# A change to a kernel

A Trainium2 kernel in raw Bass. Each change is traced through the code before it is run; then its result is given, and at the end why.

## The inputs

From the reference program:

~~~python
D_MODEL = 1024
BATCH = 1
SEQ = 1024
DEPTH = 2
DEC_BATCH = 8
DEC_SEQ = 8
PAST_LEN = 256
PAGE_SIZE = 128
N_A = DEPTH // 2
N_B = DEPTH - N_A
RET_HEADS = 8
RET_DK = D_MODEL // RET_HEADS
RET_DV = 2 * RET_DK
RET_QK_W = RET_HEADS * RET_DK
RET_V_W = RET_HEADS * RET_DV
RET_IN_W = 2 * RET_QK_W + 2 * RET_V_W
RET_CHUNK = 128
ROPE_BASE = 10000.0
SB_HEADS = 16
SB_DH = D_MODEL // SB_HEADS
SB_W = SB_HEADS * SB_DH
SB_IN_W = 2 * SB_W
SB_QBLOCK = 128
SB_BIAS_INIT = -6.0
EPS = 1e-6
kernel_name = "yoco_retention_stickbreaking_step"
F32 = jnp.float32
_drawn_inputs = setup_inputs
def setup_inputs(seed: int = 0) -> dict:
    key = jax.random.key(seed)
    ks = jax.random.split(key, 24)
    n_pages = PAST_LEN // PAGE_SIZE
    n_used = DEC_BATCH * n_pages
    n_pool = n_used + max(n_used // 4, 1)
    nrm = jax.random.normal
    page_table = jax.random.permutation(ks[0], n_pool)[:n_used].reshape(DEC_BATCH, n_pages).astype(jnp.int32)
    return {
        "x_prompt": nrm(ks[1], (BATCH, SEQ, D_MODEL), F32),
        "x_sample": nrm(ks[2], (DEC_BATCH, DEC_SEQ, D_MODEL), F32),
        "state_ret": 0.1 * nrm(ks[3], (N_A, DEC_BATCH, RET_HEADS, RET_DK, RET_DV), F32),
        "cache_k": nrm(ks[4], (n_pool, PAGE_SIZE, SB_HEADS, SB_DH), F32),
        "cache_v": nrm(ks[5], (n_pool, PAGE_SIZE, SB_HEADS, SB_DH), F32),
        "page_table": page_table,
        "c_prompt": nrm(ks[6], (BATCH, D_MODEL), F32),
        "c_sample": nrm(ks[7], (DEC_BATCH, D_MODEL), F32),
        "ada_w": nrm(ks[8], (DEPTH, D_MODEL, 3 * D_MODEL), F32) * D_MODEL ** -0.5,
        "ada_b": 0.01 * nrm(ks[9], (DEPTH, 3 * D_MODEL), F32),
        "norm_g": 1.0 + 0.05 * nrm(ks[10], (DEPTH, D_MODEL), F32),
        "ret_w_in": nrm(ks[11], (N_A, D_MODEL, RET_IN_W), F32) * D_MODEL ** -0.5,
        "ret_norm_g": 1.0 + 0.05 * nrm(ks[12], (N_A, RET_V_W), F32),
        "ret_w_out": nrm(ks[13], (N_A, RET_V_W, D_MODEL), F32) * RET_V_W ** -0.5,
        "kv_norm_g": 1.0 + 0.05 * nrm(ks[14], (D_MODEL,), F32),
        "w_kv": nrm(ks[15], (D_MODEL, 2 * SB_W), F32) * D_MODEL ** -0.5,
        "sb_q_g": 1.0 + 0.05 * nrm(ks[16], (N_B, SB_DH), F32),
        "sb_k_g": 1.0 + 0.05 * nrm(ks[17], (SB_DH,), F32),
        "sb_w_in": nrm(ks[18], (N_B, D_MODEL, SB_IN_W), F32) * D_MODEL ** -0.5,
        "sb_w_out": nrm(ks[19], (N_B, SB_W, D_MODEL), F32) * SB_W ** -0.5,
        "sb_bias": SB_BIAS_INIT + 0.5 * nrm(ks[20], (N_B, SB_HEADS), F32),
    }
def setup_inputs(seed=0):
    import zlib
    import numpy as np
    out = dict(_drawn_inputs(seed))
    spreads = {}
    factors = {'ret_norm_g': 2.675, 'sb_q_g': 42.999, 'sb_bias': 5.026}
    for name, (base, spread) in spreads.items():
        noise = np.random.default_rng([zlib.crc32(name.encode()), seed]).standard_normal(out[name].shape)
        drawn = base * np.exp(spread * noise) if base else spread * noise
        out[name] = __import__('jax').numpy.asarray(drawn.astype(out[name].dtype))
    for name, factor in factors.items():
        out[name] = (out[name] * factor).astype(out[name].dtype)
    return out
~~~

## The kernel

This version passes the check below. Parts that the changes do not touch are left out, as marked.

~~~python
import math
from contextlib import ExitStack
import concourse.bass as bass
from concourse import mybir
from concourse.alu_op_type import AluOpType as ALU
ACT = mybir.ActivationFunctionType
AX = mybir.AxisListType
F32 = mybir.dt.float32
F32R = mybir.dt.float32r
I32 = mybir.dt.int32
P = 128
D = 1024
KD = D // P
SEQ = 1024
NPT = SEQ // P
NT = NPT + 1
DB, DS = 8, 8
NS = DB * DS
NC = 1 + DB
# ... lines 20 to 22 left out
H = 8
DK, DV = 128, 256
# ... lines 25 to 29 left out
def semaphores(nc, ctx, prefix):
    made = []
    def sem(name):
        made.append(nc.alloc_semaphore(f"{prefix}_{name}"))
        return made[-1]
# ... lines 35 to 39 left out
def rows(t):
    return P if t < NPT else NS
class Count:
# ... lines 43 to 53 left out
    def leave(self, turns):
        assert self.n == self.per, (self.n, self.per)
        self.base, self.n, self.turn = self.base + turns * self.per, 0, None
def build_program(nc, t_in, t_out):
    ctx = ExitStack()
    with ctx:
        persist = Persistent(nc, ctx, t_in)
        banks = ExitStack()
        at = nc.sbuf_base
        with ExitStack() as layer:
            h = Modulated(nc, layer)
            head = HeadWeights(nc, layer)
            opening(nc, t_in, persist, h, head)
            first = FirstWeights(nc, "ro", t_in["ret_w_out"][0], H * DV // P)
            ahead = RetainedAhead(nc, at, banks.enter_context(nc.psum_tensor("rt_acc", [P, 2, NB], F32)), first)
            retention_heads(nc, t_in, t_out, persist, h, head, first, ahead)
        late = ExitStack()
        late_sem = semaphores(nc, late, "pa")
        with ExitStack() as middle:
            pairs = PairBuffers(nc)
# ... lines 74 to 83 stand in the diff
        attention(nc, t_in, t_out, persist, proj, first, sa, held, pairs, kq_stored, late, late_sem)
        output(nc, t_in, t_out, persist, first, sa, held)
class Persistent:
    def __init__(self, nc, ctx, t_in):
        def sb(name, shape, dt=F32):
            return ctx.enter_context(nc.sbuf_tensor(name, shape, dt))
        self.ident = sb("ident", [P, P])
        self.gain = sb("gain", [P, 3, KD, NC])
        self.shift = sb("shift", [P, 3, KD, NC])
        self.gate = sb("gate", [NC, 2, D])
# ... lines 94 to 99 left out
        self.retained = nc.dram_tensor("retained", (H * DV, NT * P), F32, kind="Internal").ap()
        self.q_rows = nc.dram_tensor("q_rows", (NT * P, D), F32, kind="Internal").ap()
        self.g_cols = nc.dram_tensor("g_cols", (D, NT * P), F32, kind="Internal").ap()
        self.x_mid = nc.dram_tensor("x_mid", (NT * P, D), F32, kind="Internal").ap()
        self.gates = nc.dram_tensor("gates", (2, NC, D), F32, kind="Internal").ap()
        self.attended = nc.dram_tensor("attended", (D, NT * P), F32, kind="Internal").ap()
class Modulated:
    def __init__(self, nc, ctx):
        self.hi = ctx.enter_context(nc.sbuf_tensor("rt_h_hi", [P, KD, SEQ + 2 * NS], F32R))
        self.lo, self.raw = overlaid(nc, ctx, "rt_h_lo", "rt_h_raw", [P, KD, SEQ])
        self.raw_s = ctx.enter_context(nc.sbuf_tensor("rt_h_raw_s", [P, KD, NS], F32))
class HeadWeights:
# ... lines 112 to 123 left out
    def load(self, sp, t_in, h):
        w_in = t_in["ret_w_in"][0].rearrange("(k p) n -> p k n", p=P)
        sp.dma_start(self.w_raw[:, :, 0:DK], w_in[:, :, bass.ds(h * DK, DK)]).then_inc(self.loaded, 16)
        sp.dma_start(self.w_raw[:, :, DK:2 * DK], w_in[:, :, bass.ds(h * DK + H * DK, DK)]).then_inc(self.loaded, 16)
        sp.dma_start(self.w_raw[:, :, 2 * DK:self.QKV], w_in[:, :, bass.ds(h * DV + 2 * H * DK, DV)]).then_inc(self.loaded, 16)
def opening(nc, t_in, ps, h, head):
    ctx = ExitStack()
    with ctx:
        def sb(name, shape, dt=F32):
            return ctx.enter_context(nc.sbuf_tensor(f"op_{name}", shape, dt))
        sem = semaphores(nc, ctx, "op")
# ... lines 135 to 146 left out
        squares = sb("squares", [P, D])
        small = sb("small", [P, 3, NT])
        ss, root, rstd = small[:, 0], small[:, 1], small[:, 2]
        xn = sb("xn", [P, 2, D])
        x_ring = sb("x_ring", [P, XR, D])
        assert nc.sbuf_base <= head.at + 2 * KD * DV * 4
        def bank(name, n=1):
            return ctx.enter_context(nc.psum_tensor(f"op_{name}", [P, n, NB], F32))
        tr, acc, tr_c, tr_v, tr_m = bank("tr", 4), bank("acc"), bank("tr_c"), bank("tr_v"), bank("tr_m")
# ... lines 156 to 160 left out
        squared, rooted, inverted, scaled, turned, taken = (sem("squared"), sem("rooted"), sem("inverted"), sem("scaled"),
                                                            sem("turned"), sem("taken"))
        ada_used, added, mod_turned = sem("ada_used"), sem("added"), sem("mod_turned")
# ... lines 164 to 178 left out
        def _(pool):
            def load_tile(t):
                pool.dma_start(x_ring[0:rows(t), t % XR, :], input_rows(t_in, t)).then_inc(x_loaded[t % XR], 16)
# ... lines 182 to 189 left out
            for l in range(2):
                pool.dma_start(ps.gate[:, l, :], t_in["ada_b"][l:l + 1, 2 * D:3 * D].to_broadcast([NC, D])).then_inc(bias_loaded, 16)
# ... lines 192 to 198 left out
        def _(act):
            act.wait_ge(loaded, 96)
            nc.scalar.activation(cond_act[:], cond[:], ACT.Silu).then_inc(act_done, 1)
            for t in range(NT):
# ... lines 203 to 206 left out
                nc.scalar.activation(squares[0:r], x_ring[0:r, t % XR, :], ACT.Square, accum_out=ss[0:r, t:t + 1]).then_inc(squared, 1)
# ... lines 208 to 212 left out
        def _(pe):
# ... lines 214 to 219 left out
            def turn(t):
# ... lines 221 to 227 left out
                last.then_inc(turned, 1)
# ... lines 229 to 241 left out
            pe.wait_ge(added, 1)
# ... lines 243 to 246 left out
        def _(dve):
# ... lines 248 to 255 left out
            def scale(t):
                r = rows(t)
# ... lines 258 to 260 left out
                if t >= 2:
                    dve.wait_ge(turned, t - 1)
                nc.vector.tensor_scalar(xn[0:r, t % 2, :], x_ring[0:r, t % XR, :], rstd[0:r, t:t + 1], None, ALU.mult).then_inc(scaled, 1)
            def take(t):
                r = rows(t)
                dve.wait_ge(turned, t + 1)
                for n in range(2):
                    src = tr[:, 2 * (t % 2) + n, :].rearrange("p (k c) -> p k c", c=P)[:, :, 0:r]
                    dst = h.raw[:, 4 * n:4 * n + 4, t * P:t * P + r] if t < NPT else h.raw_s[:, 4 * n:4 * n + 4, :]
                    nc.vector.tensor_copy(dst, src).then_inc(taken, 1)
            def vectors():
# ... lines 272 to 275 left out
                nc.vector.tensor_copy(ps.gain[:, 1, :, :], vec_t[:, 2 * KD:3 * KD].unsqueeze(2).to_broadcast([P, KD, NC]))
# ... lines 277 to 285 left out
            nc.vector.tensor_tensor(mod[:], acc[:, 0, :], bias[:], ALU.add).then_inc(added, 1)
            dve.wait_ge(mod_turned, 1)
            m = tr_m[:, 0, :].rearrange("p (k c r) -> p c k r", k=4, c=CGS)[:, :, :, 0:NC]
            def by_half(buf):
                return buf.rearrange("p (c k) r -> p c k r", c=2)
            nc.vector.tensor_copy(by_half(ps.shift[:, 0]), m[:, 0:2])
# ... lines 292 to 311 stand in the diff
            xn_free(act, n, t)
            if q >= 2:
                act.wait_ge(turned, q - 1)
            nc.scalar.activation(xn[0:rows(t), q % 2, :], x(t), ACT.Copy, scale=rstd[0:rows(t), t:t + 1]).then_inc(scaled, 1)
        if n == 0 and s in unrated:
            r, done = rows(s), unrated.index(s)
            if done:
                act.wait_ge(squared, done)
            nc.scalar.activation(squares[0:r], x(s), ACT.Square, accum_out=ss[0:r, s:s + 1]).then_inc(squared, 1)
            act.wait_ge(squared, done + 1)
            nc.scalar.activation(root[0:r, s:s + 1], ss[0:r, s:s + 1], ACT.Sqrt, scale=1.0 / D,
                                 bias=ps.eps[0:r]).then_inc(rooted, 1)
# ... lines 324 to 339 stand in the diff
    def dve_slot(dve, n, s):
# ... lines 341 to 358 stand in the diff
                nc.vector.tensor_tensor(cols, cols, ps.shift[:, sets[n], :, 1:NC].unsqueeze(3).to_broadcast(each),
                                        ALU.add).then_inc(full_ready, 1)
        if n == 0 and s in unrated:
            dve.wait_ge(rooted, unrated.index(s) + 1)
            nc.vector.reciprocal(rstd[0:rows(s), s:s + 1], root[0:rows(s), s:s + 1]).then_inc(inverted, 1)
    def rest_slot(engine, n, s):
        t = s - 3
        if here(n, t):
            q = order(n, t)
            engine.wait_ge(h_hi_s, q + 1)
            engine.tensor_tensor(proj.lo(t), full[:, q % 2, :, 0:rows(t)], proj.hi(t).bitcast(F32), ALU.subtract).then_inc(h_lo_s, 1)
    return act_slot, pe_slot, dve_slot, rest_slot, scaled, h_lo_s
def product(nc, dst, h_hi, h_lo, w_hi, w_lo, t, before=None):
    for k in range(KD):
# ... lines 373 to 379 left out
        else:
            nc.tensor.matmul(dst, h_hi[:, k, SEQ:SEQ + 2 * NS], w_hi[:, k, :], start=k == 0, stop=False)
            last = nc.tensor.matmul(dst, h_hi[:, k, SEQ:SEQ + 2 * NS], w_lo[:, k, :], start=False, stop=k == KD - 1)
# ... lines 383 to 403 left out
def retention_heads(nc, t_in, t_out, ps, h_in, w_of, first, ahead):
    ctx = ExitStack()
    with ctx:
        def sb(name, shape, dt=F32):
            return ctx.enter_context(nc.sbuf_tensor(f"rt_{name}", shape, dt))
        sem = semaphores(nc, ctx, "rt")
# ... lines 410 to 420 left out
        squares = sb("squares", [P, DV])
# ... lines 422 to 452 left out
        def bank(name, n=1):
            return ctx.enter_context(nc.psum_tensor(f"rt_{name}", [P, n, NB], F32))
        acc, acc_g = ahead.acc, bank("acc_g", 2)
        tr, sc, out, st = bank("tr"), bank("sc"), bank("out"), bank("st")
        consts = sem("consts")
# ... lines 458 to 460 left out
        taken, taken_g, rotated, turned = sem("taken"), sem("taken_g"), sem("rotated"), sem("turned")
        turned_out, scored, masked, attended = sem("turned_out"), sem("scored"), sem("masked"), sem("attended")
        o_taken, state_ready, new_ready = sem("o_taken"), sem("state_ready"), sem("new_ready")
        rooted, inverted, rated, stored, cleared = sem("rooted"), sem("inverted"), sem("rated"), sem("stored"), sem("cleared")
# ... lines 465 to 468 left out
        gates_stored, gates_loaded = sem("gates_stored"), sem("gates_loaded")
        k_own_s, storing, joined = sem("k_own_s"), sem("storing"), sem("joined")
        merged, merged_g, next_loaded = sem("merged"), sem("merged_g"), sem("next_loaded")
        h_full, h_hi_s, h_lo_s = sem("h_full"), sem("h_hi"), sem("h_lo")
# ... lines 473 to 494 left out
        def _(sp):
            sp.dma_start(cos[:], t_in["rope_cos"]).then_inc(consts, 16)
            sp.dma_start(sin[:], t_in["rope_sin"]).then_inc(consts, 16)
            sp.dma_start(tables[:], t_in["decays"]).then_inc(consts, 16)
            sp.dma_start(causal[:], t_in["causal"]).then_inc(consts, 16)
            sp.dma_start(own_rows[:], t_in["own_rows"]).then_inc(consts, 16)
# ... lines 501 to 518 left out
            for t in range(2):
                sp.dma_start(ahead.a_raw[:, t, 0:ahead.own, :], done[:, :, t * P:(t + 1) * P]).then_inc(ahead_loaded, 16)
            sp.wait_ge(gate_added, H + 1)
            sp.dma_start(ps.gates[0], ps.gate[:, 0, :]).then_inc(gates_stored, 16)
            kept = ps.retained[(H - 1) * DV:H * DV, :].rearrange("(u p) c -> p u c", p=P)
            for n, cols in ((2, slice(0, NB)), (3, slice(SEQ, SEQ + NS)), (5, slice(NB, SEQ))):
                sp.wait_ge(o_out, (H - 1) * TURNS + (n + 1))
                sp.dma_start(kept[:, :, cols], o_t[:, :, cols]).then_inc(last_stored, 16)
                if n == 2:
                    sp.wait_ge(gates_stored, 16)
                    load_gates(sp, ps.gates[0], ahead.gate_p, ahead.gate_s, gates_loaded)
            sp.wait_ge(last_stored, 48)
            sp.wait_ge(gates_loaded, 16 * (DB + 1))
        @block.gpsimd
        def _(pool):
# ... lines 534 to 536 left out
            def store_states(h):
                pool.wait_ge(state_ready, after(h, NPT - 1))
                pool.sem_inc(storing, 1)
                pool.dma_start(t_out["st_prompt"][0, 0][bass.ds(h, 1)].rearrange("o k e -> (o k) e"), state[:]).then_inc(stored, 16)
# ... lines 541 to 548 left out
            with pool.Fori(0, H - 1) as h:
                store_states(h)
                kept = ps.retained[bass.ds(h * DV, DV), :].rearrange("(u p) c -> p u c", p=P)
                pool.wait_ge(o_out, h * TURNS + 4)
                pool.sem_inc(storing, 1)
                pool.dma_start(kept[:, :, SEQ:SEQ + NS], o_t[:, :, SEQ:SEQ + NS]).then_inc(stored, 16)
                pool.wait_ge(o_out, (h + 1) * TURNS + 1)
                pool.dma_start(kept[:, :, 0:SEQ], o_t[:, :, 0:SEQ]).then_inc(stored, 16)
# ... lines 557 to 560 left out
        def _(pe):
# ... lines 562 to 565 left out
            def turn(h, t):
# ... lines 567 to 572 left out
                last.then_inc(turned, 1)
# ... lines 574 to 610 left out
            def gates(i, ks):
# ... lines 612 to 637 left out
            def turn_o(h, n):
# ... lines 639 to 643 left out
                for t in range(2 * m, min(2 * m + 2, NT)):
                    pe.wait_ge(rated, after(h, t))
# ... lines 646 to 649 left out
            def head(h, first=False):
                pe.wait_ge(new_ready, h + CR)
                for t in range(NT):
                    later_steps(h, t)
                    pe.wait_ge(taken, freed(h, t, 2))
                    if t == NPT:
                        pe.wait_ge(h_lo_s, H_READY)
                    def before(k, t=t):
                        if t == 0 and k % 2 == 0:
                            pe.wait_ge(w_lo_s, h * 4 + (k // 2 + 1))
                        if t < NPT and t % 2 == 0:
                            pe.wait_ge(h_lo_s, (t // 2) * KD + k + 1)
# ... lines 662 to 691 left out
            pe.wait_ge(next_loaded, 16)
# ... lines 693 to 809 left out
        def _(dve):
# ... lines 811 to 836 left out
            def gate_part(h):
                dve.wait_ge(gate_made, h + 2)
                for c in range(4):
                    gate = ps.gate[:, 0, c * DV:(c + 1) * DV]
# ... lines 841 to 922 left out
            def take_turned(h, n):
# ... lines 924 to 930 left out
                for u in range(2):
                    gain = ps.ret_g[:, bass.ds(h * 2 + u, 1)]
# ... lines 933 to 1001 left out
            dve.wait_ge(consts, 80)
# ... lines 1003 to 1009 left out
    def __init__(self, u, heads, c0, n, first, last, b=None):
        self.u, self.heads, self.c0, self.n, self.first, self.last, self.b = u, heads, c0, n, first, last, b
# ... lines 1012 to 1042 left out
        self.kept = at
# ... lines 1044 to 1079 left out
        src = rows_of[:, 4 * half:4 * half + 4, pair * 2 * DH:(pair + 1) * 2 * DH].rearrange("p t (h d) -> p t h d", h=2)
# ... lines 1081 to 1107 left out
def attention(nc, t_in, t_out, ps, proj, first, sa, held, pairs, kq_stored, ctx, sem):
    with ctx:
        def sb(name, shape, dt=F32):
            return ctx.enter_context(nc.sbuf_tensor(f"pa_{name}", shape, dt))
# ... lines 1112 to 1146 left out
        sb("pairs", [P, (pairs.end - pairs.at) // 4])
# ... lines 1148 to 1160 left out
        def bank(name, n=1):
            return ctx.enter_context(nc.psum_tensor(f"pa_{name}", [P, n, NB], F32))
# ... lines 1163 to 1175 left out
        pages_s, inputs_s, next_loaded = sem("pages_s"), sem("inputs_s"), sem("next_loaded")
# ... lines 1177 to 1234 left out
        def kq_landed(engine):
            for n, count in enumerate(KQ_STORES):
                engine.wait_ge(kq_stored[n], 16 * count)
# ... lines 1238 to 1244 left out
        def _(sp):
# ... lines 1246 to 1260 left out
            def load_g(pair):
# ... lines 1262 to 1266 left out
                sp.dma_start(g_t[:, pair % 2, :], ps.g_cols[pair * P:(pair + 1) * P, 0:SEQ]).then_inc(loaded["g"][pair % 2], 16)
                if pair:
                    load_q(2 * pair + 1)
            def load_samples():
                sp.dma_start(sa.pages[:], t_in["page_table"].rearrange("b (o n) -> o (b n)", o=1)).then_inc(pages_s, 16)
                for n, src in enumerate((ps.q_rows[SEQ:SEQ + NS, :], t_out["k_sample"].rearrange("b i h d -> (b i) (h d)"),
                                         t_out["v_sample"].rearrange("b i h d -> (b i) (h d)"))):
# ... lines 1274 to 1300 left out
            turned_at = {max(p for p in page_slots if page_slots[p][0] == b) + 1: b for b in range(DB)}
            for p in range(NPC):
                at = pieces[p]
                if p in turned_at and turned_at[p] + RING < DB:
# ... lines 1305 to 1314 left out
                if p == HALF + 10:
                    for n in range(2):
                        sp.wait_ge(g_stored[n], 16 * len(range(n, NT, 2)))
                    sp.dma_start(sa.g_t[:], ps.g_cols[:, SEQ:SEQ + NS].rearrange("(k p) c -> p k c", p=P)).then_inc(gates_loaded, 16)
                for b in range(RING, DB):
# ... lines 1320 to 1328 stand in the diff
            for t in range(held.FIRST, NPT):
                sp.dma_start(held.raw[:, t - held.FIRST], rest[:, :, t * P:(t + 1) * P]).then_inc(ahead_loaded, 16)
            sp.wait_ge(ahead_loaded, 16 * (NPT - held.FIRST))
            sp.wait_ge(rows_loaded, 16 * (DB + 1))
        @block.gpsimd
        def _(pool):
            def store_gates(t):
# ... lines 1336 to 1339 left out
                else:
                    dst = half[:, SEQ:SEQ + NS].rearrange("(d p) c -> p d c", p=P)
                    src = gates_s.rearrange("p (d c) -> p d c", d=4)
                pool.dma_start(dst, src).then_inc(g_stored[t % 2], 16)
            def store(pair):
                pool.wait_ge(gated, pair + 1)
                pool.dma_start(ps.attended[pair * P:(pair + 1) * P, 0:SEQ], g_t[:, pair % 2, :]).then_inc(stored[pair % 2], 16)
# ... lines 1347 to 1358 left out
        def _(pe):
# ... lines 1360 to 1552 left out
            pe.wait_ge(next_loaded, 16)
# ... lines 1554 to 1569 left out
        def _(act):
            def split_k(head):
# ... lines 1572 to 1575 left out
                nc.scalar.copy(k_parts[:, hh, :, 0, :], src[:, :, hh, :]).then_inc(k_hi_s, 1)
            def take_k(head, part):
                act.wait_ge(k_turned, k_at(head, part) + 1)
                nc.scalar.copy(k_t[:, head // 2 % 2, head % 2, part * NB:(part + 1) * NB], kq[:, 0, :]).then_inc(k_taken, 1)
            def take_q(g):
# ... lines 1581 to 1583 left out
                nc.scalar.copy(q_hi[:, g % 2].rearrange("p h n c -> p (h n c)"), kq[:, 0, :]).then_inc(q_hi_s, 1)
# ... lines 1585 to 1625 left out
            def take_pages(b, q):
# ... lines 1627 to 1629 left out
                nc.scalar.copy(sa.k_t[:, b % 2, 2 * q:2 * q + 2, 0:PAST], kq[:, 0, :].rearrange("p (k c) -> p k c", k=2)).then_inc(sk_taken, 1)
# ... lines 1631 to 1669 left out
            def split_a(t):
                nc.scalar.copy(held.hi(t)[:, 0:held.LOADED], held.raw[:, t - held.FIRST])
                nc.scalar.copy(held.hi(t)[:, held.LOADED], held.own_raw[:, t * P:(t + 1) * P]).then_inc(a_hi_s, 1)
# ... lines 1673 to 1675 left out
            act.wait_ge(next_loaded, 16)
            for n in range(2):
                act.wait_ge(g_stored[n], 16 * len(range(n, NT, 2)))
            for k in range(KD):
                nc.scalar.copy(held.w_hi[:, k, :], first.raw[:, k, :]).then_inc(wo_hi_s, 1)
            split_a(held.FIRST + 2)
        @block.vector
        def _(dve):
# ... lines 1684 to 1762 left out
            def gate(u):
# ... lines 1764 to 1826 left out
            rest_a(held.FIRST + 1)
            for k in range(KD):
                dve.wait_ge(wo_hi_s, k + 1)
                dve.wait_ge(first_made, k + 1)
# ... lines 1831 to 1837 stand in the diff
            return ctx.enter_context(nc.sbuf_tensor(f"ro_{name}", shape, dt))
        sem = semaphores(nc, ctx, "ro")
        KT = first.KT
        NH = D // NB
        AHEAD = ahead.AHEAD
# ... lines 1843 to 1846 left out
        w_hi, a_hi, a_lo, a_raw = ahead.w_hi, ahead.a_hi, ahead.a_lo, ahead.a_raw
        assert nc.sbuf_base <= ahead.w_at, (nc.sbuf_base, ahead.w_at)
        sb("ahead", [P, (ahead.end - nc.sbuf_base) // 4])
        assert nc.sbuf_base >= ahead.end - 4
        second_lo, second_raw = overlaid(nc, ctx, "ro_w_lo1", "ro_w_raw1", [P, KT, NB])
        w_lo, w_raw = [first.lo, second_lo], [first.raw, second_raw]
        gate_p, gate_s = ahead.gate_p, ahead.gate_s
        scaled = sb("scaled", [P, 2, NB])
        xn = sb("xn", [P, D])
        full = sb("full", [P, KD, P])
# ... lines 1857 to 1862 left out
        made, scaled_s, half_added, added = sem("made"), sem("scaled_s"), sem("half_added"), sem("added")
        kq_loaded, squared, rooted, inverted = sem("kq_loaded"), sem("squared"), sem("rooted"), sem("inverted")
        normed, turned, full_ready, h_hi_s, h_lo_s = sem("normed"), sem("turned"), sem("full_ready"), sem("h_hi_s"), sem("h_lo_s")
        block = ctx.enter_context(nc.Block(no_gpsimd_drain=True))
        SECOND = [0, 1, 2, 3, 4, 5, NPT, 6, 7]
        steps = [(0, t) for t in range(NT)] + [(1, t) for t in SECOND]
        EARLY = proj.EARLY
        norm_at = {2 + 2 * t: t for t in range(EARLY)}
        ss, root, rstd = rated[:, 0], rated[:, 1], rated[:, 2]
# ... lines 1872 to 1875 left out
        def bank(s):
            return ahead.acc[:, s % AR, :] if s % AR < 2 else later[:, s % AR - 2, :]
        @block.sync
        def _(sp):
            def load_a(s):
                t = steps[s][1]
                if s > 2:
                    sp.wait_ge(made, s - 2)
                sp.dma_start(a_raw[:, s % 2, :, 0:rows(t)], retained[:, :, t * P:t * P + rows(t)]).then_inc(a_loaded[s % 2], 16)
            def load_x(n):
                cols = slice(n * NB, (n + 1) * NB)
                sp.dma_start(x[:, 0:NPT, cols], t_in["x_prompt"][0].rearrange("(t p) d -> p t d", p=P)[:, :, cols]).then_inc(x_loaded[n], 16)
# ... lines 1888 to 1895 stand in the diff
                        src = first.w.rearrange("(k p) n -> p k n", p=P)[:, part, NB:2 * NB]
                        sp.dma_start(w_raw[1][:, part, :], src).then_inc(w_loaded[q], 16)
                if s == 4:
# ... lines 1899 to 1904 stand in the diff
            def turn(t):
                pe.wait_ge(normed, t + 1)
                if t:
                    pe.wait_ge(full_ready, t)
                for k in range(KD):
                    last = nc.tensor.transpose(turned_x[:, k, :], xn[:, k * P:(k + 1) * P], ps.ident[:])
                last.then_inc(turned, 1)
            for s, (n, t) in enumerate(steps):
                if s == 0:
                    continue
                if s >= AR:
                    pe.wait_ge(added, s - AR + 1)
# ... lines 1917 to 1931 left out
        def _(act):
            def rate(i):
                t, r = SECOND[i], rows(SECOND[i])
                act.wait_ge(added, NT + i + 1)
# ... lines 1936 to 1938 left out
                if earlier:
                    act.wait_ge(turned, earlier)
                nc.scalar.activation(xn[0:r], x[0:r, t, :], ACT.Square, accum_out=ss[0:r, t:t + 1]).then_inc(squared, 1)
                act.wait_ge(squared, i + 1)
                nc.scalar.activation(root[0:r, t:t + 1], ss[0:r, t:t + 1], ACT.Sqrt, scale=1.0 / D, bias=ps.eps[0:r]).then_inc(rooted, 1)
            def norm(t):
                act.wait_ge(inverted, t + 1)
                nc.scalar.activation(xn[:], x[:, t, :], ACT.Copy, scale=rstd[:, t:t + 1]).then_inc(normed, 1)
            def split_h(t):
                act.wait_ge(full_ready, t + 1)
                nc.scalar.copy(proj.hi(t), full[:]).then_inc(h_hi_s, 1)
            def split_a(s, q):
                r, ks = rows(steps[s][1]), slice(KH * q, KH * (q + 1))
                act.wait_ge(a_loaded[s % 2], 16 * ((s - 2) // 2 + 1))
                nc.scalar.copy(a_hi[:, s % 2, ks, 0:r], a_raw[:, s % 2, ks, 0:r]).then_inc(a_hi_s, 1)
            def split_w(n, k):
                act.wait_ge(w_loaded[k // KH], 16)
                nc.scalar.copy(w_hi[:, slot(n, k), :], w_raw[n][:, k, :]).then_inc(hi_s, 1)
# ... lines 1957 to 1977 left out
        def _(dve):
# ... lines 1979 to 1992 left out
            def fill(t):
                dve.wait_ge(turned, t + 1)
                if t:
                    dve.wait_ge(h_lo_s, t)
                for k in range(KD):
                    last = nc.vector.tensor_scalar(full[:, k, :], turned_x[:, k, :], ps.gain[:, 1, k, 0:1], ps.shift[:, 1, k, 0:1],
                                                   ALU.mult, ALU.add)
                last.then_inc(full_ready, 1)
            def rest_h(t):
                dve.wait_ge(h_hi_s, t + 1)
                nc.vector.tensor_tensor(proj.lo(t), full[:], proj.hi(t).bitcast(F32), ALU.subtract).then_inc(h_lo_s, 1)
            def add(s):
# ... lines 2005 to 2008 left out
                if s >= 2:
                    dve.wait_ge(added, s if steps[s - 1][1] == NPT else s - 1)
                if t == 0:
                    dve.wait_ge(x_loaded[n], 32)
                if t < NPT:
# ... lines 2014 to 2016 left out
                    nc.vector.tensor_tensor(xs, xs, scaled[:, s % 2, :], ALU.add).then_inc(added, 1)
                    return
                xs = x[0:NS, t, cols]
                dve.wait_ge(added, s)
# ... lines 2021 to 2026 left out
                nc.vector.tensor_tensor(xs, xs, scaled[0:NS, 1, :], ALU.add).then_inc(added, 1)
# ... lines 2028 to 2043 left out
                    rest_h(norm_at[i - 2])
                if i - 1 in norm_at:
                    fill(norm_at[i - 1])
                if 0 <= i - 2 < len(proj.RATED):
                    invert(i - 2)
# ... lines 2049 to 2055 stand in the diff
            return ctx.enter_context(nc.sbuf_tensor(f"kq_{name}", shape, dt))
        sem = semaphores(nc, ctx, "kq")
        def out_rows(name):
            return (t_out[name + "_prompt"][0].rearrange("s h d -> s (h d)"),
                    t_out[name + "_sample"].rearrange("b i h d -> (b i) (h d)"))
        def scratch(ap):
            return ap[0:SEQ, :], ap[SEQ:SEQ + NS, :]
# ... lines 2063 to 2065 left out
        squares = sb("squares", [P, 2, NB])
# ... lines 2067 to 2070 left out
        xn = sb("xn", [P, 2, D])
        full = sb("full", [P, 2, KD, P])
        acc = ctx.enter_context(nc.psum_tensor("kq_acc", [P, 4, NB], F32))
        tr = ctx.enter_context(nc.psum_tensor("kq_tr", [P, 4, NB], F32))
# ... lines 2075 to 2081 left out
        stored, last_stored = kq_stored[0:2], kq_stored[2]
# ... lines 2083 to 2101 left out
        def h_free(act, n, t):
# ... lines 2103 to 2106 left out
        def xn_free(act, n, t):
# ... lines 2108 to 2116 left out
        CG, CW = 4, 3 * NB // 4
        ADA_FIRST, ADA_STEPS = NT, 2 * KD
        ADA_ADD = ADA_FIRST + ADA_STEPS
        xn_flat = xn[:].rearrange("p a b -> p (a b)")
        full_flat = full[:].rearrange("p a k c -> p (a k c)")
# ... lines 2122 to 2130 stand in the diff
        def by_head(buf, hh):
            return buf[:].rearrange("p t (h d) -> p t h d", h=2)[:, :, hh, :]
        def gates_to(t):
            return ps.g_cols[t // 2 * P:(t // 2 + 1) * P, t % 2 * NB:(t % 2 + 1) * NB]
        @block.sync
        def _(sp):
# ... lines 2137 to 2140 left out
                sp.dma_start(ada_tile(j), t_in["ada_w"][1][k * P:(k + 1) * P, c0:c0 + CG * CW]).then_inc(ada_loaded[j % 2], 16)
            for c, (w, n, _, _, _) in enumerate(chunks):
                if c >= 2:
                    sp.wait_ge(made, (c - 1) * NT)
                if c:
# ... lines 2146 to 2155 stand in the diff
                elif c == 2:
                    for j in range(2, KD + 2):
                        load_ada(j)
                elif c == 3:
                    for j in range(KD + 2, ADA_STEPS):
# ... lines 2161 to 2167 stand in the diff
            sp.dma_start(pairs.bias_row[:], t_in["sb_bias"].to_broadcast([P, AH])).then_inc(consts, 16)
            sp.dma_start(pairs.k2[:], pairs.k_rows(t_out)[:, :, 0:2 * DH]).then_inc(k_loaded, 16)
            for m in range(2):
                pairs.load_q(sp, ps, m, q_loaded)
            sp.wait_ge(q_loaded, 128)
# ... lines 2173 to 2176 left out
        def _(pe):
            def turn_gates(s):
                pe.wait_ge(taken, s + 1)
                for d in range(4):
                    last = nc.tensor.transpose(tr[:, 0, d * NS:(d + 1) * NS], out[0:NS, s % 2, d * P:(d + 1) * P], ps.ident[0:NS, 0:NS])
                last.then_inc(gates_turned, 1)
            for s, (c, t) in enumerate(steps):
# ... lines 2184 to 2188 left out
                if c == SWITCH or c == 0 and t >= proj.EARLY:
                    pe.wait_ge(h_ready, (c // SWITCH) * NT + t + 1 - proj.EARLY)
# ... lines 2191 to 2208 left out
                if 0 <= j < ADA_STEPS:
                    pe.wait_ge(ada_loaded[j % 2], 16 * (j // 2 + 1))
                    for g in range(CG):
                        last = nc.tensor.matmul(tr[32 * g:32 * g + NC, j // KD, 0:CW], ps.cond_t[:, j % KD, :],
# ... lines 2213 to 2215 left out
                if s == ADA_ADD + 2:
                    pe.wait_ge(mod_added, 1)
                    for k in range(2 * KD):
                        last = nc.tensor.transpose(tr[:, 2, k * NC:(k + 1) * NC], xn_flat[0:NC, k * P:(k + 1) * P], ps.ident[0:NC, 0:NC])
                    last.then_inc(mod_turned, 1)
        @block.scalar
        def _(act):
            def split(c, q):
# ... lines 2224 to 2227 left out
                nc.scalar.copy(w_hi[c % 2][:, part, :], raw[:, part, :]).then_inc(hi_s, 1)
            for q in range(SPLITS):
                split(0, q)
            for s, (c, t) in enumerate(steps):
# ... lines 2232 to 2235 left out
                if chunks[c][2] is not None:
# ... lines 2237 to 2240 left out
                    if t < NPT:
                        nc.scalar.activation(squares[:, m % 2, :], acc[:, s % 4, :], ACT.Square).then_inc(squared, 1)
                        nc.scalar.copy(y[:, m % 2, :], acc[:, s % 4, :]).then_inc(taken, 1)
                    else:
                        act.wait_ge(merged, c + 1)
                        nc.scalar.activation(squares[0:r, m % 2, :], y[0:r, m % 2, :], ACT.Square).then_inc(squared, 1)
# ... lines 2247 to 2262 left out
                if c == GATES and t == AHEAD_AT:
                    act.wait_ge(consts, 32)
# ... lines 2265 to 2267 left out
                    for hh in range(2):
                        nc.scalar.copy(pairs.k_parts[:, hh, :, 0, :], by_head(pairs.k2, hh)).then_inc(k_hi_s, 1)
        @block.vector
        def _(dve):
# ... lines 2272 to 2279 left out
            for s, (c, t) in enumerate(steps):
# ... lines 2281 to 2295 left out
                if c == GATES and t == 0:
                    dve.wait_ge(gates_turned, 1)
                    nc.vector.tensor_copy(gates_s, tr[:, 0, 0:4 * NS]).then_inc(gates_ready, 1)
                if chunks[c][2] is not None:
# ... lines 2300 to 2303 left out
                    nc.vector.tensor_reduce(ss[0:r, m % 2, :], heads(squares, m), AX.X, ALU.add).then_inc(summed, 1)
# ... lines 2305 to 2315 left out
                if s == ADA_ADD:
                    dve.wait_ge(ada_used, ADA_STEPS)
                    dve.wait_ge(bias_loaded, 16)
                    for n in range(2 * CG):
# ... lines 2320 to 2323 left out
                        if mid < c1:
                            gate = ps.gate[:, 1, mid - 2 * D:c1 - 2 * D]
# ... lines 2326 to 2336 left out
                if c == GATES and t == AHEAD_AT:
                    dve.wait_ge(consts, 32)
# ... lines 2339 to 2342 left out
                    nc.vector.tensor_scalar(pairs.bias_parts[:], bias_row[:], DH ** 0.5, None, ALU.mult).then_inc(bias_hi_s, 1)
# ... lines 2344 to 2384 left out
class FirstWeights:
# ... lines 2386 to 2390 left out
    def load(self, sp, loaded):
        sp.dma_start(self.raw[:], self.w.rearrange("(k p) n -> p k n", p=P)[:, :, 0:NB]).then_inc(loaded, 16)
        sp.wait_ge(loaded, 16)
# ... lines 2394 to 2397 left out
class Projection:
    EARLY = 2
# ... lines 2400 to 2422 left out
def gate_product(nc, dst, proj, n, t, k):
    rows = slice(t // 2 * P, (t // 2 + 1) * P)
# ... lines 2425 to 2433 left out
        last = nc.tensor.matmul(dst, hi, proj.w_lo[n][:, k, :], start=False, stop=t == NPT and k == KD - 1)
# ... lines 2435 to 2440 left out
def output(nc, t_in, t_out, ps, first, sa, held):
    ctx = ExitStack()
    with ctx:
        def sb(name, shape, dt=F32):
            return ctx.enter_context(nc.sbuf_tensor(f"ao_{name}", shape, dt))
        sem = semaphores(nc, ctx, "ao")
# ... lines 2447 to 2464 left out
        made, scaled_s, half_added, added = sem("made"), sem("scaled_s"), sem("half_added"), sem("added")
# ... lines 2466 to 2477 left out
        def _(sp):
            def load_x(n):
                cols = slice(n * NB, (n + 1) * NB)
                sp.dma_start(x[:, 0:NPT, cols], ps.x_mid[0:SEQ, cols].rearrange("(t p) d -> p t d", p=P)).then_inc(x_loaded[n], 16)
                sp.dma_start(x[0:NS, NPT, cols], ps.x_mid[SEQ:SEQ + NS, cols]).then_inc(x_loaded[n], 16)
# ... lines 2483 to 2489 left out
            sp.wait_ge(added, len(steps))
            sp.dma_start(t_out["y_prompt"][0][t * P:(t + 1) * P, :], x[:, t, :]).then_inc(last_stored, 16)
            sp.wait_ge(last_stored, 16)
        @block.tensor
        def _(pe):
            for s, (n, t) in enumerate(steps):
# ... lines 2496 to 2499 left out
                if s >= AR:
                    pe.wait_ge(added, s - AR + 1)
# ... lines 2502 to 2637 left out
OUTPUTS = {"y_prompt": (1, SEQ, D), "y_sample": (DB, DS, D), "st_prompt": (1, 1, H, DK, DV),
           "st_sample": (1, DB, H, DK, DV), "k_prompt": (1, SEQ, AH, DH), "v_prompt": (1, SEQ, AH, DH),
           "k_sample": (DB, DS, AH, DH), "v_sample": (DB, DS, AH, DH)}
def kernel(**inputs):
# ... lines 2642 to 2647 left out
    t_in = {name: nc.dram_tensor("in_" + name, a.shape, mybir.dt.from_np(a.dtype), kind="ExternalInput").ap()
            for name, a in arrays.items()}
    t_out = {name: nc.dram_tensor("out_" + name, shape, F32, kind="ExternalOutput").ap() for name, shape in OUTPUTS.items()}
# ... lines 2651 to 2653 left out
~~~

## The check

Each version is built for the chip and then run in the instruction-level simulator with its race detector on. The run must end, and the outputs must be finite and agree with the reference within bounds. A version can fail by a data race, a semaphore race, a deadlock, NaN or inf, wrong values, a read of memory that it has not written, or a refusal by the build. The simulator fills memory that was never written with NaN and refuses most reads of bytes that still belong to an earlier tile.

## Change 1, to the kernel above

~~~diff
--- before.py
+++ after.py
@@ -74,10 +74,11 @@
             rated = middle.enter_context(nc.sbuf_tensor("rated", [P, 3, NT], F32))
             x = middle.enter_context(nc.sbuf_tensor("x", [P, NT, D], F32))
             proj = Projection(nc)
+            x_stored = late_sem("x_stored")
             with banks:
-                retained_out(nc, t_in, persist, first, x, rated, proj, ahead)
+                retained_out(nc, t_in, persist, first, x, rated, proj, ahead, x_stored)
             kq_stored = [late_sem(name) for name in ("kq_stored0", "kq_stored1", "kq_last_stored")]
-            shared_kv_and_queries(nc, t_in, t_out, persist, x, rated, proj, pairs, kq_stored)
+            shared_kv_and_queries(nc, t_in, t_out, persist, x, rated, proj, pairs, kq_stored, x_stored)
         first = FirstWeights(nc, "ao", t_in["sb_w_out"][0], KD)
         sa = SampleBuffers(nc, proj.kept)
         held = Held(nc, sa, pairs, ctx.enter_context(nc.psum_tensor("z", [P, 2, NB], F32)))
@@ -292,20 +293,24 @@
             for c in range(2):
                 nc.vector.scalar_tensor_tensor(ps.gain[:, 0, 4 * c:4 * c + 4, :], m[:, 2 + c], 1.0,
                                                vec_t[:, 4 * c:4 * c + 4].unsqueeze(2).to_broadcast([P, 4, NC]), ALU.add, ALU.mult)
-def tile_preparation(nc, ps, sem, sets, x, xn, full, squares, small, tr, proj, xn_free, h_free):
+def tile_preparation(nc, ps, sem, sets, x, xn, full, squares, small, tr, proj, xn_free, h_free, x_stored):
     ss, root, rstd = small[:, 0], small[:, 1], small[:, 2]
     squared, rooted, inverted, scaled = sem("x_squared"), sem("x_rooted"), sem("x_inverted"), sem("x_scaled")
     turned, sample_scaled, full_ready = sem("turned_x"), sem("sample_scaled"), sem("full_ready")
-    h_hi_s, h_lo_s = sem("h_hi_s"), sem("h_lo_s")
+    h_hi_s, h_lo_s, kept = sem("h_hi_s"), sem("h_lo_s"), sem("kept")
     EARLY = proj.EARLY
     unrated = [t for t in range(NT) if t not in proj.RATED]
     def order(n, t):
         return n * NT + t - EARLY
     def here(n, t):
         return (0 if n else EARLY) <= t < NT
+    def turns(n, t):
+        return here(n, t) and (n == 0 or t < EARLY)
+    def turned_back(t):
+        return x(t, P).rearrange("p (k c) -> p k c", k=KD)[:, :, 0:rows(t)]
     def act_slot(act, n, s):
         t = s - 1
-        if here(n, t):
+        if turns(n, t):
             q = order(n, t)
             if t in unrated:
                 act.wait_ge(inverted, unrated.index(t) + 1)
@@ -324,16 +329,20 @@
         t = s - 2
         if here(n, t):
             q = order(n, t)
+            if n == 0:
+                act.wait_ge(turned, q + 1)
+                act.wait_ge(x_stored, 16 * NT)
+                nc.scalar.copy(turned_back(t), tr(q)[:, :, 0:rows(t)]).then_inc(kept, 1)
             act.wait_ge(full_ready, q + 1)
             h_free(act, n, t)
             nc.scalar.copy(proj.hi(t), full[:, q % 2, :, 0:rows(t)]).then_inc(h_hi_s, 1)
     def pe_slot(pe, n, s):
         t = s - 1
-        if here(n, t):
+        if turns(n, t):
             r, q = rows(t), order(n, t)
             pe.wait_ge(scaled, q + 1)
             if q >= 2:
-                pe.wait_ge(full_ready, q - 1)
+                pe.wait_ge(kept, min(q - 1, NT - EARLY))
             for k in range(KD):
                 last = nc.tensor.transpose(tr(q)[:, k, 0:r], xn[0:r, q % 2, k * P:(k + 1) * P], ps.ident[0:r, 0:r])
             last.then_inc(turned, 1)
@@ -341,18 +350,23 @@
         t = s - 2
         if here(n, t):
             q = order(n, t)
-            dve.wait_ge(turned, q + 1)
+            if t < EARLY:
+                dve.wait_ge(turned, q + 1)
+                src = tr(q)
+            else:
+                dve.wait_ge(kept, t - EARLY + 1)
+                src = turned_back(t)
             if q >= 2:
                 dve.wait_ge(h_lo_s, q - 1)
             if t < NPT:
                 for k in range(KD):
-                    last = nc.vector.tensor_scalar(full[:, q % 2, k, :], tr(q)[:, k, :], ps.gain[:, sets[n], k, 0:1],
+                    last = nc.vector.tensor_scalar(full[:, q % 2, k, :], src[:, k, :], ps.gain[:, sets[n], k, 0:1],
                                                    ps.shift[:, sets[n], k, 0:1], ALU.mult, ALU.add)
                 last.then_inc(full_ready, 1)
             else:
                 each = [P, KD, DB, DS]
                 cols = full[:, q % 2, :, 0:NS].rearrange("p k (b i) -> p k b i", b=DB)
-                nc.vector.tensor_tensor(cols, tr(q)[:, :, 0:NS].rearrange("p k (b i) -> p k b i", b=DB),
+                nc.vector.tensor_tensor(cols, src[:, :, 0:NS].rearrange("p k (b i) -> p k b i", b=DB),
                                         ps.gain[:, sets[n], :, 1:NC].unsqueeze(3).to_broadcast(each),
                                         ALU.mult).then_inc(sample_scaled, 1)
                 dve.wait_ge(sample_scaled, n + 1)
@@ -1320,9 +1334,9 @@
                     if p == sample_at[b - RING] + 5:
                         load_values(b)
             sp.wait_ge(sk_turned, 4 * DB)
+            first.load(sp, next_loaded)
             sp.wait_ge(scored, sample_at[DB - 1] + 1)
             load_gates(sp, ps.gates[1], held.gate_p, held.gate_s, rows_loaded)
-            first.load(sp, next_loaded)
             for n in range(2):
                 sp.wait_ge(stored[n], 16 * len(range(n, PAIRS - 1, 2)))
             rest = ps.attended[0:held.LOADED * P, :].rearrange("(k p) c -> p k c", p=P)
@@ -1831,7 +1845,7 @@
                 nc.vector.tensor_tensor(first.lo[:, k, :], first.raw[:, k, :], held.w_hi[:, k, :].bitcast(F32),
                                         ALU.subtract).then_inc(wo_lo_s, 1)
             rest_a(held.FIRST + 2)
-def retained_out(nc, t_in, ps, first, x, rated, proj, ahead):
+def retained_out(nc, t_in, ps, first, x, rated, proj, ahead, x_stored):
     ctx = ExitStack()
     with ctx:
         def sb(name, shape, dt=F32):
@@ -1888,8 +1902,14 @@
                 sp.dma_start(x[0:NS, NPT, cols], t_in["x_sample"].rearrange("b i d -> (b i) d")[:, cols]).then_inc(x_loaded[n], 16)
             load_a(2)
             load_x(0)
+            def store_x(i):
+                t = SECOND[i]
+                sp.wait_ge(added, NT + i + 1)
+                sp.dma_start(ps.x_mid[t * P:t * P + rows(t), :], x[0:rows(t), t, :]).then_inc(x_stored, 16)
             for s in range(3, len(steps)):
                 load_a(s)
+                if s >= NT + 3:
+                    store_x(s - NT - 3)
                 if s == 3:
                     for q in range(2):
                         part = slice(KH * q, KH * (q + 1))
@@ -1899,6 +1919,8 @@
                     load_x(1)
                 if s == NT + 2:
                     sp.dma_start(proj.first_raw[:], t_in["w_kv"].rearrange("(k p) n -> p k n", p=P)[:, :, 2 * NB:3 * NB]).then_inc(kq_loaded, 16)
+            for i in range(NT - 3, NT):
+                store_x(i)
             sp.wait_ge(kq_loaded, 16)
         @block.tensor
         def _(pe):
@@ -2049,7 +2071,7 @@
             add(len(steps) - 1)
 KQ_STEPS = 7 * NT
 KQ_STORES = (KQ_STEPS // 2, KQ_STEPS // 2, 1)
-def shared_kv_and_queries(nc, t_in, t_out, ps, x, rated, proj, pairs, kq_stored):
+def shared_kv_and_queries(nc, t_in, t_out, ps, x, rated, proj, pairs, kq_stored, x_stored):
     ctx = ExitStack()
     with ctx:
         def sb(name, shape, dt=F32):
@@ -2122,9 +2144,9 @@
         def ada_tile(j):
             return (xn_flat, full_flat)[j % 2][:, 0:CG * CW]
         act_slot, pe_slot, dve_slot, rest_slot, _, h_ready = tile_preparation(
-            nc, ps, sem, [1, 2], lambda t: x[0:rows(t), t, :], xn, full, squares[:].rearrange("p a b -> p (a b)"), rated,
-            lambda q: tr[:, 2 * (q % 2):2 * (q % 2) + 2, :].rearrange("p a (k c) -> p (a k) c", c=P), proj, xn_free, h_free)
-        x_stored, consts = sem("x_stored"), sem("consts")
+            nc, ps, sem, [1, 2], lambda t, r=None: x[0:r or rows(t), t, :], xn, full, squares[:].rearrange("p a b -> p (a b)"), rated,
+            lambda q: tr[:, 2 * (q % 2):2 * (q % 2) + 2, :].rearrange("p a (k c) -> p (a k) c", c=P), proj, xn_free, h_free, x_stored)
+        gates_stored, consts = sem("gates_stored"), sem("consts")
         k_loaded, q_loaded, k_hi_s, bias_hi_s = sem("k_loaded"), sem("q_loaded"), sem("k_hi_s"), sem("bias_hi_s")
         assert nc.sbuf_base <= proj.at
         block = ctx.enter_context(nc.Block(no_gpsimd_drain=True))
@@ -2146,10 +2168,8 @@
                     sp.dma_start(w_raw[c % 2][:], w.rearrange("(k p) n -> p k n", p=P)[:, :, n * NB:(n + 1) * NB]).then_inc(w_loaded[c % 2], 16)
                 if c == SWITCH + 1:
                     sp.wait_ge(mod_ready, 1)
-                    sp.dma_start(ps.gates[1], ps.gate[:, 1, :]).then_inc(x_stored, 16)
+                    sp.dma_start(ps.gates[1], ps.gate[:, 1, :]).then_inc(gates_stored, 16)
                 if c == 1:
-                    sp.dma_start(ps.x_mid[0:SEQ, :].rearrange("(t p) d -> p t d", p=P), x[:, 0:NPT, :]).then_inc(x_stored, 16)
-                    sp.dma_start(ps.x_mid[SEQ:SEQ + NS, :], x[0:NS, NPT, :]).then_inc(x_stored, 16)
                     sp.wait_ge(h_ready, NT - proj.EARLY)
                     load_ada(0)
                     load_ada(1)
@@ -2161,7 +2181,7 @@
                         load_ada(j)
                     sp.wait_ge(ada_used, ADA_STEPS)
                     sp.dma_start(full_flat[0:NC, 0:2 * D], t_in["ada_b"][1:2, 0:2 * D].to_broadcast([NC, 2 * D])).then_inc(bias_loaded, 16)
-            sp.wait_ge(x_stored, 48)
+            sp.wait_ge(gates_stored, 16)
             for n in range(2):
                 sp.wait_ge(stored[n], 16 * len(range(n, (SWITCH + 1) * NT, 2)))
             sp.dma_start(pairs.far_below[:], t_in["far_below"]).then_inc(consts, 16)
~~~

### Trace

1. Hunks in order.
 - `build_program`: new `late_sem("x_stored")`, given to `retained_out` and `shared_kv_and_queries`.
 - `tile_preparation`: new semaphore `kept`, `turns`, and `turned_back(t)`, a view of `x` tile t as [P, 8, rows].
 - `act_slot`: scaling runs under `turns`. In pass 0, ACT copies `tr(q)` to `x` and increments `kept`.
 - `pe_slot`: `turns`, and a wait on `kept` instead of `full_ready`.
 - `dve_slot`: the source is `tr(q)` or `turned_back(t)`.
 - Attention SP: `first.load` moves ahead of the `scored` wait and `load_gates`.
 - `retained_out` SP: nine `store_x` DMAs to `ps.x_mid`.
 - `shared_kv_and_queries`: two `x_mid` DMAs removed, `gates_stored` added, final wait 48 becomes 16, and the `x` lambda takes a row count.

2. Counts of turns. EARLY = 2, so pass 0 has t = 2..8, q = 0..6. Pass 1 has t = 0..8, q = 7..15, and `turns` keeps only t = 0, 1, which are q = 7, 8. `scaled` and `turned` each reach 9, without gaps. In pass 1 DVE waits `turned` for 8 and 9 only. `full_ready`, `h_hi_s` and `h_lo_s` still count all 16, so `pe.wait_ge(h_ready, (c // SWITCH) * NT + t + 1 - proj.EARLY)` keeps its meaning; its last value is 9 + 9 - 2 = 16.

3. Reuse of `tr`. Slot q%2 is banks 0-1 or 2-3. PE at q = 2 waits `kept` 1, which is ACT's copy of q = 0. At q = 5 it waits 4, the copy of q = 3. At q = 7 it waits 6 (q = 5), and at q = 8, min(7, 7) = 7 (q = 6). Each is the former turned tile of the slot. Does DVE still read `tr` in pass 0? No: for t >= EARLY it takes `turned_back(t)`. The readers of q = 7 and 8 are DVE, and no later turn reuses those slots.

4. Other users of `tr`. The ada matmuls write banks 0 and 1 from step 9 on. They wait `ada_loaded`, whose DMAs follow `sp.wait_ge(h_ready, NT - proj.EARLY)` = 7. `h_lo_s` 7 follows `full_ready` 7, which follows `kept` 7, so both slots have been read. That chain also frees `xn` (turned before kept) and `full` for `ada_tile`. `turn_gates` writes bank 0 in chunk GATES. If that chunk lies at or after SWITCH, the `h_ready` waits there cover DVE's read of q = 8; the constant's value is left out, and the last slot-0 reader now comes earlier than before.

5. Overwriting `x`. Who still needs the original of tile t?
 - The scaling of tile t finishes before `turned`, since PE waits `scaled` q+1, and the copy waits `turned` q+1.
 - The Square of an unrated tile is followed by ACT's own wait on `squared`.
 - The store to `x_mid` is guarded by `act.wait_ge(x_stored, 16 * NT)` = 144.
 - Pass 1 scales tiles 0 and 1 again, and pass 0 never overwrites those.
 No reader of the original is left unordered.

6. Is 144 reached, and is it unambiguous? The loop over s = 3..17 stores for s >= 12, i = 0..5; the tail loop adds i = 6, 7, 8. Nine DMAs of 16 make 144. The Trainium skill's DMA page warns that a shared semaphore can be filled by a later DMA's partial completions; here the only threshold is the complete sum, so no partial mix meets it.

7. Is the stored tile final? `store_x(i)` waits `added` NT+i+1, the same threshold that `rate(i)` uses before squaring the whole row. The first trip waits 10, i = 5 waits 15, i = 8 waits 18 = len(steps). The sample tile's last addition carries `added`. Its first-half columns were added in the first nine steps. `x_mid` rows for t = 8 are 1024..1087.

8. Can SP stall? At s = 12 it has issued `load_a(12)`, then waits `added` 10, the addition of step 9. At s = 17 it waits `added` 15, the addition of step 14, with load 17 issued. The weight loads and the `first_raw` DMA at s = 11 are already issued. The printed DVE lines show no addition needing a load more than three steps ahead; parts of that loop are left out.

9. Stores in flight beyond the block. `retained_out` ends on `kq_loaded`, not `x_stored`. The `x` tensor belongs to `middle` and the semaphore to `late`, so neither is released there. Meanwhile the next block only reads `x` until ACT's 144 wait. `output` reads `x_mid` two blocks later, after ACT has passed that wait; `kq_stored` is likewise carried by `late`.

10. Deadlock between ACT and DVE. ACT slot s copies tile s-2, increments `kept`, and only then waits `full_ready`. DVE slot s waits `kept`, writes `full`, and later inverts tile s, which ACT wants in slot s+1. ACT's Square and Sqrt of tile s precede the copy. PE slot s needs `kept` from ACT slot s-1. The copy needs `turned` from PE slot s-1. Every edge points backwards, so there is no cycle.

11. DVE source in pass 1. For t = 2 it waits `kept` 1, for t = 8 `kept` 7, already final. Does skipping `xn_free` for t >= 2 drop the protection of `full` or of the new gain? Tiles 0 and 1 go first on the same DVE queue with the whole scaled/turned chain, and `dve.wait_ge(h_lo_s, q - 1)` guards each `full` slot. The body of `xn_free` is left out.

12. Legality and initialisation. `x(8, P)` covers partitions 64..127, which the sample rows never wrote. The ACT copy writes all 128 partitions at columns 0:64 of each k, and DVE reads exactly `[:, :, 0:NS]`. The transpose of 64 rows fills 128 PSUM partitions. The ACT read spans two banks, which the Trainium skill's advanced page allows for one instruction. The destination is fp32 SBUF. DVE's operands start at partition 0, so no quadrant mismatch arises. Values are plain fp32 copies.

13. `gates_stored`: one DMA of 16, final wait 16. The two removed DMAs were the other 32 of the old 48.

14. `first.load` now follows only `sk_turned` 4*DB. Could `first.raw` lie over sample buffers live until `scored`? `first` is allocated before `sa` and `held`, and the constructor's lines are left out. `next_loaded` also no longer implies the last `scored`. ACT writes `held.w_hi` behind it, but in program order after its own sample work and the `g_stored` waits. `load_gates`, which writes `held.gate_p`, keeps its `scored` wait. No printed line shows an overlap. This is the least closed point.

15. Weighing. The riskiest new access is ACT's overwrite of `x` while stores may be in flight; `act.wait_ge(x_stored, 16 * NT)` closes it, and the `kept` counts close the PSUM reuse. What remains is the unseen placement of `first.raw` and `held.w_hi`, which could give a data race. The forecast is a pass.

Verdict before the run: it passes the check (chance of passing: 80 in 100).

### Result

The version passed the check. It also gave the right result on a Trainium2 chip.

## Why change 1 passed

A near version failed with a data race:

~~~text
PsumBankConflict: PSUM bank conflict (core 0): Activation READ(kq_tr) and the earlier DVE READ(kq_tr) both use PSUM bank 4, partitions 0-31, and nothing orders them: the earlier instruction is DVE instruction #1073 and engine Activation is only synchronized with DVE instructions through #1069.
[cut]
~~~

From that version to this one:

~~~diff
--- before.py
+++ after.py
@@ -343,5 +343,4 @@
             pe.wait_ge(scaled, q + 1)
             if q >= 2:
-                pe.wait_ge(full_ready, q - 1)
                 pe.wait_ge(kept, min(q - 1, NT - EARLY))
             for k in range(KD):
@@ -352,5 +351,5 @@
         if here(n, t):
             q = order(n, t)
-            if turns(n, t):
+            if t < EARLY:
                 dve.wait_ge(turned, q + 1)
                 src = tr(q)
~~~

The easiest place to break was the reading of `tr(q)` in pass 0. ACT now copies that tile into `x`, and DVE needs the same values. Here `if t < EARLY:` is false for tiles 2 to 8, so DVE takes `dve.wait_ge(kept, t - EARLY + 1)` and reads `turned_back(t)` in SBUF. ACT alone reads those PSUM banks in pass 0. DVE reads `tr(q)` only for q = 7 and 8 of pass 1, where `if n == 0:` keeps ACT from copying.

The near version tested `if turns(n, t):`, true for every pass-0 tile. DVE then waited for `turned` (and, from q = 2, for `h_lo_s` of the tile two before) and read `tr(q)`, while ACT's copy also waited for `turned` and `x_stored`; neither waited for the other. That matches the message: ACT read and DVE read of `kq_tr`, bank 4, unordered. Likely DVE #1073 is one of the `tensor_scalar` instructions of a pass-0 tile in slot 0.

The deciding rule is in the Trainium skill's PSUM page, and the message applies it: two engines may not use one bank and quadrant at once, two reads included. The near version was not run on a chip. The page measured ScalarE-read with VectorE-read raising the error with mostly wrong data, so harm is likely there.

The trace in hindsight. Step 3 decided it, with "for t >= EARLY it takes `turned_back(t)`", which leaves ACT the sole pass-0 reader. It used this for slot reuse and never stated that two reads of one bank conflict; step 15 ranked the `x` overwrite first.

Step 10 is false in "Every edge points backwards": DVE slot s waits for `kept` from ACT slot s, and ACT slot s waits for `full_ready` from DVE slot s. The order inside the slot, `kept` first, prevents the cycle.

Steps 4, 8, 11 and 14 rested partly on left-out lines. The pass settles for the simulator the doubts about `first.raw` in step 14 and the gates chunk in step 4; the printed code does not.

To carry over. When a change adds a second engine reading a PSUM tile, check that something orders the two reads, or that one engine reads a copy behind a semaphore, since two reads of one bank and quadrant also conflict.
